# A change to a kernel

A Trainium2 kernel in raw Bass. Each change is traced through the code before it is run; then its result is given, and at the end why.

## The inputs

From the reference program:

~~~python
D_MODEL = 1024
BATCH = 1
SEQ = 256
DEPTH = 1
MEM_LEN = 256
N_BRANCH = 3
MIX_W = D_MODEL // 2
CONV_K = 3
SB_HEADS = 8
SB_HEAD_DIM = MIX_W // SB_HEADS
SB_BLOCK = 128
RET_HEADS = 4
RET_HEAD_DIM = MIX_W // RET_HEADS
RET_CHUNK = 128
XA_HEADS = 4
XA_HEAD_DIM = D_MODEL // XA_HEADS
D_FF = 4 * D_MODEL
ROPE_BASE = 10000.0
EPS = 1e-6
SPLIT_POINTS = tuple(MIX_W * i for i in range(1, 11))
IN_COLS = 10 * MIX_W + N_BRANCH * D_MODEL
DEPTH_2 = 2
N_A_LAYERS = DEPTH_2 // 2
N_B_LAYERS = DEPTH_2 - N_A_LAYERS
DN_ALPHA = (2 * DEPTH_2) ** 0.25
DN_BETA = (8 * DEPTH_2) ** -0.25
SSD_EXPAND = 2
SSD_D_INNER = SSD_EXPAND * D_MODEL
SSD_HEAD_DIM = 64
SSD_N_HEADS = SSD_D_INNER // SSD_HEAD_DIM
SSD_N_GROUPS = 8
SSD_HEADS_PER_GROUP = SSD_N_HEADS // SSD_N_GROUPS
SSD_D_STATE = 128
SSD_CONV = 4
SSD_CHUNK = 128
SSD_GN = SSD_N_GROUPS * SSD_D_STATE
SSD_CONV_DIM = SSD_D_INNER + 2 * SSD_GN
SSD_IN_DIM = 2 * SSD_D_INNER + 2 * SSD_GN + SSD_N_HEADS
SSD_DT_MIN = 0.001
def setup_inputs(seed=0):
    out = dict(first_inputs(seed))
    for name, value in second_inputs(seed + 1).items():
        if name != "x":
            out[name + "_2"] = value
    return out
def setup_inputs(seed=0):
    import zlib
    import numpy as np
    out = dict(_drawn_inputs(seed))
    spreads = {}
    factors = {'b_gate': 8.0,
     'conv_b': 5.17,
     'ret_norm_g': 8.0,
     'norm_xa_g': 8.0,
     'norm_mem_g': 8.0,
     'norm_mlp_g': 3.18,
     'ssd_conv_b_2': 5.761,
     'ssd_D_2': 3.034,
     'ssd_norm_g_2': 7.69,
     'kv_norm_g_2': 8.0,
     'q_norm_g_2': 8.0,
     'ffn_conv_b_2': 6.644}
    for name, (base, spread) in spreads.items():
        noise = np.random.default_rng([zlib.crc32(name.encode()), seed]).standard_normal(out[name].shape)
        drawn = base * np.exp(spread * noise) if base else spread * noise
        out[name] = __import__('jax').numpy.asarray(drawn.astype(out[name].dtype))
    for name, factor in factors.items():
        out[name] = (out[name] * factor).astype(out[name].dtype)
    return out
~~~

## The kernel

This version passes the check below. Parts that the changes do not touch are left out, as marked.

~~~python
import math
from contextlib import ExitStack
import concourse.bass as bass
import numpy as np
from concourse import mybir
F32 = mybir.dt.float32
F32R = mybir.dt.float32r
I32 = mybir.dt.int32
ALU = mybir.AluOpType
ACT = mybir.ActivationFunctionType
AX_X = mybir.AxisListType.X
P = 128
T = 256
NT = T // P
D = 1024
KD = D // P
MIX = D // 2
SB_HEADS, SB_DIM = 8, 64
RET_HEADS, RET_DIM = 4, 128
XA_HEADS, XA_DIM = 4, 256
D_FF = 4 * D
INNER = 2 * D
SSD_HEADS, SSD_P, SSD_GROUPS = 32, 64, 8
XBC = INNER + 2 * SSD_GROUPS * P
MLA_HEADS, NOPE, ROPE = 8, 128, 64
Q_RANK, KV_RANK = 384, 256
FFN = 2816
FFN_TILES = FFN // P
ALPHA = 4 ** 0.25
# ... lines 30 to 39 stand in the diff
    for h in range(SSD_HEADS):
        steps.append(("head", h))
        if h % 8 == 2 and h > 8:
            steps += [("none", 0), ("norm", h // 8 - 1)]
        if h % 8 == 3 and h > 8:
            steps += [("none", 0), ("yT", h // 8 - 1)]
    steps.append(("tail", SSD_HEADS))
# ... lines 47 to 53 stand in the diff
    c = np.zeros((P, C_END), np.float32)
    c[:, C_IDENT:C_TRI] = np.eye(P)
# ... lines 56 to 63 stand in the diff
    a[:, A_M3:A_D3] = np.concatenate([strict, np.ones((P, P)), strict], 1)
    gamma = np.log1p(-np.exp2(-5.0 - np.arange(RET_HEADS)))
    for h in range(RET_HEADS):
        rel = np.arange(T)[None, :] - i[:, None]
        decay = np.where(rel >= 0, np.exp(np.maximum(rel, 0) * gamma[h]), 0.0) * RET_DIM ** -0.5
        a[:, A_D3 + h * TRI:A_D3 + (h + 1) * TRI] = np.concatenate([decay, decay[:, :P]], 1)
    half = RET_DIM // 2
# ... lines 71 to 80 left out
        self.units, self.at = [], {}
        self.drains, self.fills = [0] * 8, [0] * 8
        self.use = {}
        self.turn, self.summed = 0, 0
    def unit(self, key, w, k0, kt, c0, n):
        assert key not in self.at, key
        self.at[key] = len(self.units)
        self.units.append((w.rearrange("(k p) n -> p k n", p=P)[:, k0:k0 + kt, c0:c0 + n], kt, n))
    def gemm(self, key, unit, bank=None):
        if bank is None:
            bank, self.turn = self.turn, (self.turn + 1) % 4
        assert key not in self.use, key
        self.use[key] = (bank, self.drains[bank], ("unit", self.at[unit]))
        self.drains[bank] += 1
    def small(self, key, bank):
        assert key not in self.use, key
        self.use[key] = (bank, self.drains[bank], ("fill", self.fills[bank]))
# ... lines 98 to 100 left out
        assert key not in self.use, key
        self.use[key] = (bank, self.drains[bank], (signal, value))
# ... lines 103 to 176 left out
    def quad(name, weights, kchunks, banks):
        for k in range(kchunks):
            for c in range(2):
                p.unit((name, k, c), weights, 4 * k, 4, 512 * c, 512)
        p.sums(name, [(name, kchunks - 1, c) for c in range(2)], banks)
# ... lines 182 to 206 left out
    def mlp_up(g):
        p.unit(("up", g), w["w_up"][0], 0, KD, 256 * g, 256)
        p.gemm(("up", g), ("up", g), g % 3)
    def mlp_down(g):
        p.unit(("down", g), w["w_down"][0], 2 * g, 2, 0, D)
# ... lines 212 to 260 left out
        up, down = w["ffn_up_2"][layer], w["ffn_down_2"][layer]
# ... lines 262 to 311 left out
def build(nc, w, out):
    plan_ = plan(w)
    use, at, units = plan_.use, plan_.at, plan_.units
    ctx = ExitStack()
    with ctx:
        def sb(name, shape, dt=F32):
            return ctx.enter_context(nc.sbuf_tensor(name, shape, dt))
        def sem(name):
            return ctx.enter_context(nc.semaphore(name))
        with ExitStack() as landing:
            raw = [landing.enter_context(nc.sbuf_tensor(f"raw{i}", [P, UNIT], F32)) for i in range(SLOTS)]
        wlo = [sb(f"wlo{i}", [P, UNIT], F32R) for i in range(SLOTS)]
        whi = [sb(f"whi{i}", [P, UNIT], F32R) for i in range(SLOTS)]
# ... lines 325 to 331 stand in the diff
        rows = sb("rows", [P, 4, D])
        xn = sb("xn", [P, NT, D])
# ... lines 334 to 348 stand in the diff
            n = int(np.prod(shape))
            assert off + n <= ARENA, (off, n)
# ... lines 351 to 354 left out
        ident, tri, mask3, invf = cst[:, C_IDENT:C_TRI], cst[:, C_TRI:C_MASK], cst[:, C_MASK:C_BIG], cst[:, C_INVF:C_END]
# ... lines 356 to 374 left out
        pvraw = room(S0, 5, P)
        memN = room(8320, NT, D)
        h1N = room(6272, NT, D)
        hN = room(10368, NT, D)
# ... lines 379 to 384 left out
        bcT, xsN, szN = room(0, 16, T), room(4096, NT, INNER), room(8192, NT, INNER)
# ... lines 386 to 389 left out
        dec = [room(14336 + TRI * b, TRI) for b in range(3)] + [crow[:, :]]
# ... lines 391 to 398 left out
        bank = [ctx.enter_context(nc.psum_tensor(f"bank{i}", [P, 512], F32)) for i in range(8)]
        landed = [sem(f"landed{i}") for i in range(SLOTS)]
        hi_split, lo_split = sem("hi_split"), sem("lo_split")
        unit_used = sem("unit_used")
        bank_summed = sem("bank_summed")
        filled = [sem(f"filled{i}") for i in range(8)]
        drained = [sem(f"drained{i}") for i in range(8)]
        x_in = [sem(f"x_in{t}") for t in range(NT)]
        ident_in = sem("ident_in")
        cst_in, cst_a_in, pv_in = sem("cst_in"), sem("cst_a_in"), sem("pv_in")
        mem_in, small_in, pos_in = sem("mem_in"), sem("small_in"), sem("pos_in")
        row_in = [sem(f"row_in{s}") for s in range(4)]
        act_step, dve_step = sem("act_step"), sem("dve_step")
        pool_step = sem("pool_step")
        x_hi = sem("x_hi")
# ... lines 414 to 426 stand in the diff
        def view(buf, kt, n):
            return buf[:, 0:kt * n].rearrange("p (k n) -> p k n", k=kt)
        def wait_bank(eng, key):
            b, _, (kind, n) = use[key]
            if kind == "unit":
                eng.wait_ge(unit_used, n + 1)
            elif kind == "fill":
                eng.wait_ge(filled[b], n + 1)
            else:
                eng.wait_ge({"sb_av": sb_av, "ssd_y": ssd_y, "m_o": m_o, "bank_summed": bank_summed}[kind], n)
            return bank[b]
        def wait_drained(eng, key):
            b, n, _ = use[key]
            eng.wait_ge(drained[b], n + 1)
# ... lines 441 to 449 left out
        def _(sp):
            x_tiles = w["x"][0].rearrange("(t p) n -> p t n", p=P)
            sp.dma_start(xn[:, 0, :], x_tiles[:, 0, :]).then_inc(x_in[0], 16)
            for u, (src, kt, n) in enumerate(units):
                if u >= SLOTS:
                    sp.wait_ge(unit_used, u - SLOTS + 1)
                sp.dma_start(view(raw[u % SLOTS], kt, n), src).then_inc(landed[u % SLOTS], 16)
# ... lines 457 to 463 stand in the diff
        def _(pool):
            def row(slot, vector, n=D):
                dst = rows[:, slot:slot + n // D, :].rearrange("p s n -> p (s n)")
                pool.dma_start(dst, vector.partition_broadcast(P)).then_inc(row_in[slot], 16)
            powers = [0]
            def rsqrt_tiles():
                for t in range(NT):
                    powers[0] += 1
                    pool.wait_ge(ms_ready, powers[0])
                    nc.gpsimd.tensor_tensor(rstd[:, t:t + 1], ms[:, t:t + 1], mhalf[:, t:t + 1], ALU.pow).then_inc(rstd_ready, 1)
            def rsqrt(n, first=0):
# ... lines 475 to 477 left out
                nc.gpsimd.tensor_tensor(rstd[:, c], ms[:, c], mhalf[:, c], ALU.pow).then_inc(rstd_ready, 1)
            def after_norm(n):
                pool.wait_ge(normed, 4 * (n + 1))
# ... lines 481 to 483 left out
            rsqrt_tiles()
            blocks = [(0, 0, w["ssd_conv_w_2"].rearrange("a j (c p) -> (a j c) p", p=P)),
                      (3, 8, w["ffn_conv_b_2"].rearrange("a (c p) -> (a c) p", p=P)),
# ... lines 487 to 493 stand in the diff
            for blk, r0, src in blocks:
                pool.dma_start(pvraw[r0:r0 + src.shape[0], blk, :], src).then_inc(pv_in, 16)
            pos = w["positions_2"][0].rearrange("(t p o) -> p t o", p=P, o=1)
            for t in range(NT):
                pool.dma_start(pos_i[:, t:t + 1], pos[:, t, :]).then_inc(pos_in, 16)
# ... lines 499 to 505 stand in the diff
            pool.dma_start(row_ret, w["ret_norm_g"][0].partition_broadcast(P)).then_inc(small_in, 16)
            rsqrt(8)
# ... lines 508 to 511 left out
            after_norm(0)
            row(0, w["final_g"])
            rsqrt_tiles()
# ... lines 515 to 535 stand in the diff
            rsqrt(2, 2)
            rsqrt_tiles()
            rsqrt_tiles()
        @block.scalar
        def _(act):
            A = nc.scalar.activation
            steps, parts, nxt = [0], [0], [0]
            def mark(ins):
                ins.then_inc(act_step, 1)
                steps[0] += 1
            def chain(ins):
                mark(ins)
                act.wait_ge(act_step, steps[0])
            def split(u):
                _, kt, n = units[u]
# ... lines 551 to 556 left out
            def part(dst, src):
                A(dst, src, ACT.Copy).then_inc(x_hi, 1)
                parts[0] += 1
            def part_bank(dst, key, n=2):
                part(dst, pair(wait_bank(act, key), n))
            def copy_bank(dst, key, src):
                b = wait_bank(act, key)
                A(dst, src(b), ACT.Copy).then_inc(drained[use[key][0]], 1)
            def xT_parts(name, dst):
                for j in range(4):
                    part_bank(dst[:, 2 * j:2 * j + 2, :], (name, j))
            act.dma_start(xn[:, 1, :], w["x"][0].rearrange("(t p) n -> p t n", p=P)[:, 1, :]).then_inc(x_in[1], 16)
            act.dma_start(ident, w["constants"][:, C_IDENT:C_TRI]).then_inc(ident_in, 16)
# ... lines 570 to 572 left out
            for name, dst in (("sq", sqT), ("sk", skT)):
                for j in range(2):
                    hi()
# ... lines 576 to 582 stand in the diff
            A(identr[:, :], ident, ACT.Copy).then_inc(cst_r, 1)
            A(bigr[:, :], cst[:, C_BIG:C_INVF], ACT.Copy).then_inc(cst_r, 1)
            act.wait_ge(sin_arg, 2)
            A(sinm[:, :, :], sinm[:, :, :], ACT.Sin).then_inc(sin_done, 1)
            A(cosm[:, :, :], cosm[:, :, :], ACT.Sin).then_inc(sin_done, 1)
# ... lines 588 to 662 left out
            for k in range(XA_HEADS + 3):
# ... lines 664 to 666 left out
                if 1 <= k <= XA_HEADS:
# ... lines 668 to 670 left out
                    for t in range(NT):
                        e = A(xp[i % 2][:, t, :], b[:, T * t:T * t + T], ACT.Exp, bias=nmx[:, i % 2, t:t + 1],
                              scale=XA_DIM ** -0.5, accum_out=rsum[:, i % 2, t:t + 1])
                    e.then_inc(drained[use[("xs", i)][0]], 1)
                if 2 <= k <= XA_HEADS + 1:
                    copy_bank(xpT[k % 2], ("xp", k - 2), pair)
                if k >= 3:
# ... lines 678 to 684 stand in the diff
                A(up_r[g % 3], pair(b), ACT.Relu).then_inc(drained[g % 3], 1)
                wait_drained(act, key)
                A(up_s[g % 3], up_r[g % 3], ACT.Square).then_inc(up_sq, 1)
                act.wait_ge(up_sq, g + 1)
                A(r_hi[:, 2 * (g % 3):2 * (g % 3) + 2, :], up_s[g % 3], ACT.Copy).then_inc(x_hi, 1)
# ... lines 690 to 708 left out
            for m in range(16):
# ... lines 710 to 717 left out
                for ct in range(2):
                    A(scv[m % 2][:, ct, :], b[:, T * ct:T * ct + T], ACT.Identity, scale=pv[:, 96 + tile + ct:97 + tile + ct],
                      bias=pv[:, 520 + tile + ct:521 + tile + ct])
                A(spad[m % 2][:, :, 3:3 + T], pair(b), ACT.Copy).then_inc(drained[use[key][0]], 1)
                if m == 0:
                    wait_drained(act, "dt")
                    chain(A(dtv[:, :, :], dtb[:, :, :], ACT.Abs))
                    chain(A(dtv[:, :, :], dtv[:, :, :], ACT.Exp, scale=-1.0))
                    A(dtv[:, :, :], dtv[:, :, :], ACT.Ln, bias=1.0).then_inc(dt_log, 1)
                    act.wait_ge(small_in, 96)
# ... lines 728 to 734 stand in the diff
            xs_copy(6)
            nc.scalar.preload_act_table_set("exp_and_others")
            for u in range(SSD_UNITS):
# ... lines 738 to 756 stand in the diff
                            tile = 4 * (h % 2) + 2 * j
                            if h >= 2:
                                act.wait_ge(unit_used, at[("so", h - 2, 1)] + 1)
# ... lines 760 to 762 left out
            def ffn_first(layer, g, x):
# ... lines 764 to 768 left out
                for ct in range(2):
                    tile = FFN_TILES * x + 2 * g + ct
                    wcol, bcol = 128 + 132 * layer + 88 + tile, 392 + 44 * layer + tile
                    A(fcv[p_][x][:, ct, :], b[:, T * ct:T * ct + T], ACT.Identity, scale=pv[:, wcol:wcol + 1],
                      bias=pv[:, bcol:bcol + 1])
# ... lines 774 to 846 left out
        def _(dve):
            V = nc.vector
            steps, parts, nxt, powers = [0], [0], [0], [0]
            def mark(ins):
                ins.then_inc(dve_step, 1)
                steps[0] += 1
            def chain(ins):
                mark(ins)
                dve.wait_ge(dve_step, steps[0])
# ... lines 856 to 865 left out
            def part(dst_lo, src, dst_hi):
                parts[0] += 1
                dve.wait_ge(x_hi, parts[0])
                return V.tensor_tensor(dst_lo, src, dst_hi.bitcast(F32), ALU.subtract)
# ... lines 870 to 872 left out
            def xT_parts(name, lo_, hi_):
                for j in range(4):
                    part_bank(lo_, hi_, (name, j), slice(2 * j, 2 * j + 2))
            def done(key):
                return drained[use[key][0]]
# ... lines 878 to 882 left out
            def inverse(n, eps, rms, first=0):
                dve.wait_ge(dve_step, steps[0])
                c = slice(first, first + n)
                if rms:
                    chain(V.tensor_tensor(msq[:, c], mv[:, c, 0], mv[:, c, 0], ALU.mult))
                    V.scalar_tensor_tensor(ms[:, c], msq[:, c], eps, mv[:, c, 1], ALU.add, ALU.add).then_inc(ms_ready, 1)
                else:
                    V.tensor_scalar(ms[:, c], mv[:, c, 1], eps, None, ALU.add).then_inc(ms_ready, 1)
                powers[0] += 1
                return powers[0]
            def wait_inverse(k):
                dve.wait_ge(rstd_ready, k)
            halves = (slice(0, 512), slice(512, D))
            def tile_inverse(t, eps, rms):
                dve.wait_ge(dve_step, steps[0])
                m, v = mv[:, t, 0:1], mv[:, t, 1:2]
                if rms:
                    chain(V.tensor_tensor(msq[:, t:t + 1], m, m, ALU.mult))
                    V.scalar_tensor_tensor(ms[:, t:t + 1], msq[:, t:t + 1], eps, v, ALU.add, ALU.add).then_inc(ms_ready, 1)
                else:
                    V.tensor_scalar(ms[:, t:t + 1], v, eps, None, ALU.add).then_inc(ms_ready, 1)
# ... lines 904 to 907 left out
            def rms_out(dst, src, slot, uses, last=NT - 1):
                dve.wait_ge(row_in[slot], 16 * uses)
                for t in range(NT):
                    wait_inverse(powers[0] - (NT - 1) + t)
# ... lines 912 to 925 stand in the diff
                    wait_drained(dve, key)
                    mark(V.bn_stats(bn[:, t, c, :], x_))
                    if c == 1:
                        dve.wait_ge(dve_step, steps[0])
                        mark(V.bn_aggr(mv[:, t, :], bn[:, t, 0:2, :]))
                        tile_inverse(t, eps, rms)
                        if after_tile is not None and t == 0:
                            after_tile()
            def layer_norm(name, gain, bias, alpha=ALPHA):
                def scale(t):
                    mark(V.scalar_tensor_tensor(xn[:, t, :], xn[:, t, :], mv[:, t, 0:1], rows[:, gain[0], :], ALU.subtract, ALU.mult))
                dve.wait_ge(row_in[gain[0]], 16 * gain[1])
                dve.wait_ge(row_in[bias[0]], 16 * bias[1])
                residual(name, LN_EPS, False, alpha, lambda: scale(0))
                for t in range(NT):
                    if t:
                        scale(t)
                    wait_inverse(powers[0] - (NT - 1) + t)
                    dve.wait_ge(dve_step, steps[0])
                    for c in halves:
                        V.scalar_tensor_tensor(xn[:, t, c], xn[:, t, c], rstd[:, t:t + 1], rows[:, bias[0], c], ALU.mult, ALU.add)\
                            .then_inc(normed, 1)
# ... lines 948 to 1118 left out
            for k in range(XA_HEADS + 3):
# ... lines 1120 to 1130 left out
                        V.tensor_scalar(xp[i % 2][:, t, :], xp[i % 2][:, t, :], rinv[:, i % 2, t:t + 1], None, ALU.mult)\
                            .then_inc(xa_p, 1)
                if k >= 3:
# ... lines 1134 to 1143 stand in the diff
                dve.wait_ge(x_hi, mlp_parts + g + 1)
                V.tensor_tensor(r_lo[:, s, :], up_s[g % 3], r_hi[:, s, :].bitcast(F32), ALU.subtract).then_inc(up_lo, 1)
            for g in range(2):
                lo()
                mlp_part(g)
            lo()
            for g in range(2, MLP_GROUPS):
                lo()
# ... lines 1152 to 1164 stand in the diff
                key = ("bc", m) if m < 8 else ("xc", m - 8)
# ... lines 1166 to 1184 stand in the diff
                        y = scv[m % 2][:, ct, :]
                        ins = V.scalar_tensor_tensor(y, spad[m % 2][:, ct, tap:tap + T], pv[:, 32 * tap + tile + ct:32 * tap + tile + ct + 1],
                                                     y, ALU.mult, ALU.add)
                        if tap:
                            mark(ins)
                    if tap:
                        dve.wait_ge(dve_step, steps[0])
                ins.then_inc(s_conv, 1)
                if m == 0:
                    b = wait_bank(dve, "dt")
                    V.tensor_tensor(dtb[:, :, :], b[:, 0:2 * SSD_HEADS].rearrange("p (t h) -> p t h", t=NT),
                                    row_dt[:, :].unsqueeze(1).to_broadcast([P, NT, SSD_HEADS]), ALU.add).then_inc(done("dt"), 1)
# ... lines 1197 to 1220 left out
            def gate(q):
                for t in range(NT):
                    y = yN[q % 2][:, t, :]
                    wait_drained(dve, ("y", q, t))
                    wait_drained(dve, ("zz", q, t))
                    mark(V.tensor_tensor(y, y, szN[:, t, MIX * q:MIX * q + MIX], ALU.mult))
            def group_stats(q):
                dve.wait_ge(dve_step, steps[0])
                groups = [(2 * t + g, yN[q % 2][:, t, 256 * g:256 * g + 256]) for t in range(NT) for g in range(2)]
                for i, y in groups:
                    mark(V.bn_stats(bn[:, i, 0, :], y))
# ... lines 1232 to 1238 stand in the diff
                gains = rows[:, 2:4, :].rearrange("p s n -> p (s n)")
                for t in range(NT):
# ... lines 1241 to 1245 left out
            prepare(0)
            for u in range(SSD_UNITS):
# ... lines 1248 to 1253 stand in the diff
                            add_sums(q - 1)
                        wait_drained(dve, ("row", h))
                        b = wait_bank(dve, ("CB", h // 4))
                        V.tensor_tensor(dec[h % 4], dec[h % 4], b[:, 0:TRI], ALU.mult)\
                            .then_inc(done(("CB", h // 4)) if h % 4 == 3 else s_w, 1)
# ... lines 1259 to 1275 left out
            def ffn_taps(layer, g, x):
                key = ("fu", layer, g, x)
                wait_drained(dve, key)
                for tap in (1, 0):
                    for ct in range(2):
# ... lines 1281 to 1283 left out
                        ins = V.scalar_tensor_tensor(y, fpad[g % 2][x][:, ct, tap:tap + T], pv[:, wcol:wcol + 1], y, ALU.mult, ALU.add)
# ... lines 1285 to 1353 left out
            for a in range(4):
# ... lines 1355 to 1357 left out
                cs = [c_[:, :, :].unsqueeze(2).to_broadcast([P, NT, 2, 32]) for c_ in (cosm, sinm)]
# ... lines 1359 to 1366 left out
            scale = (NOPE + ROPE) ** -0.5
            blocks = (slice(0, P), slice(P, TRI))
            for k in range(MLA_HEADS + 3):
                if k < MLA_HEADS:
                    b = wait_bank(dve, ("ms", k))
                    V.scalar_tensor_tensor(mss[k % 2], b[:, 0:TRI], scale, mask3, ALU.mult, ALU.add).then_inc(done(("ms", k)), 1)
# ... lines 1373 to 1382 left out
                if k >= 4 and k % 2 == 0:
                    j = (k - 4) // 2
                    part_bank(h_lo, h_hi, ("mo", j), slice(2 * j, 2 * j + 2))
            for _ in range(3):
                lo()
            layer_norm(lambda c, t: ("ao", c, t), (3, 2), (0, 4))
            ffn_pads()
            xT_parts("h7", h_lo, h_hi)
            lo()
            ffn(1)
            layer_norm(lambda c, t: ("ffn", 1, c, t), (1, 4), (2, 4))
        @block.tensor
        def _(pe):
            M = nc.tensor.matmul
            halves_normed = [0]
            def claim(key):
                b, n, _ = use[key]
                if n:
                    pe.wait_ge(drained[b], n)
                return bank[b]
            def fill(key):
                return filled[use[key][0]]
            def three(o, a_hi, a_lo, b_hi, b_lo, start, stop_):
                M(o, a_hi, b_hi, start=start, stop=False)
                M(o, a_hi, b_lo, start=False, stop=False)
                return M(o, a_lo, b_hi, start=False, stop=stop_)
            def weights(u):
                _, kt, n = units[u]
                pe.wait_ge(lo_split, u + 1)
                return view(whi[u % SLOTS], kt, n), view(wlo[u % SLOTS], kt, n), kt, n
            def b_unit(u, x_hi_, x_lo_, outs, tile0=0, ready=None):
                w_hi, w_lo, kt, n = weights(u)
                for c in range(n // P):
                    if c % 2 == 0:
                        b = outs(c // 2)
                    o = b[:, T * (c % 2):T * (c % 2) + T]
                    for k in range(kt):
                        if ready is not None and c == 0:
                            ready(tile0 + k)
                        cs = slice(P * c, P * c + P)
                        last = three(o, w_hi[:, k, cs], w_lo[:, k, cs], x_hi_[:, tile0 + k, :], x_lo_[:, tile0 + k, :], k == 0, k == kt - 1)
                last.then_inc(unit_used, 1)
# ... lines 1425 to 1449 left out
            def transpose_x(name, src):
                for t in range(NT):
                    for j in range(4):
                        if j % 2 == 0:
                            halves_normed[0] += 1
                            pe.wait_ge(normed, halves_normed[0])
                        b = claim((name, j)) if t == 0 else bank[use[(name, j)][0]]
                        for ct in range(2):
                            k = 2 * j + ct
                            last = nc.tensor.transpose(b[:, T * ct + P * t:T * ct + P * t + P], src[:, t, P * k:P * k + P], ident)
                        if t == 1:
                            last.then_inc(fill((name, j)), 1)
# ... lines 1462 to 1464 left out
            def xT_ready(name):
                def ready(tile):
                    if tile % 2 == 0:
                        wait_drained(pe, (name, tile // 2))
                return ready
            def one(key):
                return lambda j: claim(key)
            pe.wait_ge(ident_in, 16)
            transpose_x("h1", h1N)
            for name in ("sq", "sk"):
# ... lines 1475 to 1488 stand in the diff
            pe.wait_ge(cst_a_in, 16)
            for k in range(14):
# ... lines 1491 to 1494 left out
                if k < SB_HEADS:
# ... lines 1496 to 1498 left out
                    M(b[:, T:TRI], skT[r, hd, P:T], sqT[r, hd, P:T], start=True, stop=True).then_inc(fill(("z", k)), 1)
# ... lines 1500 to 1504 left out
                if 2 <= k <= SB_HEADS + 1:
# ... lines 1506 to 1512 left out
                    cs = slice(SB_DIM * i, SB_DIM * i + SB_DIM)
# ... lines 1514 to 1580 left out
            def quad(name, kchunks, x_hi_, x_lo_, tile_of, ready):
                banks = [[claim((name, c, t)) for t in range(NT)] for c in range(2)]
                for k in range(kchunks):
                    ready(k)
                    for c in range(2):
                        a_unit(at[(name, k, c)], x_hi_, x_lo_, tile_of(k), banks[c], k == 0, k == kchunks - 1, (k, c) == (kchunks - 1, 1))
# ... lines 1587 to 1596 left out
            for k in range(XA_HEADS + 3):
# ... lines 1598 to 1616 left out
                if k >= 3:
# ... lines 1618 to 1624 left out
                    for e in range(2):
                        for mt in range(2):
                            c = XA_DIM * i + P * e
                            last = M(b[:, T * e:T * e + T], vN[:, mt, c:c + P], xpT[i % 2][:, mt, :], start=mt == 0, stop=mt == 1)
                    last.then_inc(fill(("xo", i)), 1)
# ... lines 1630 to 1645 stand in the diff
            transpose_x("h4", xn)
            for j in range(8):
                b_unit(at[("bc", j)], h_hi, h_lo, one(("bc", j)), ready=None if j else xT_ready("h4"))
                if j == 0:
                    w_hi, w_lo, kt, n = weights(at["dt"])
# ... lines 1651 to 1655 left out
                    last.then_inc(unit_used, 1)
                if j == 4:
# ... lines 1658 to 1660 left out
                    for t in range(NT):
                        last = M(b[:, SSD_HEADS * t:SSD_HEADS * (t + 1)], tri, dta[:, t, :], start=True, stop=True)
                    last.then_inc(fill("cum"), 1)
                if j == 6:
# ... lines 1665 to 1671 stand in the diff
                b = claim(("xsN", j))
                for t in range(NT):
                    for ct in range(2):
                        last = nc.tensor.transpose(b[:, T * t + P * ct:T * t + P * ct + P], sxT[j % 2][:, ct, P * t:P * t + P], ident)
                last.then_inc(fill(("xsN", j)), 1)
            for j in range(8):
                b_unit(at[("xc", j)], h_hi, h_lo, one(("xc", j)))
# ... lines 1679 to 1692 stand in the diff
                    M(b[:, 0:T], bcT[:, g, 0:P], bcT[:, 8 + g, :], start=True, stop=True)
                    M(b[:, T:TRI], bcT[:, g, P:T], bcT[:, 8 + g, P:T], start=True, stop=True).then_inc(fill(("CB", g)), 1)
            def ssd_y_of(h):
                wait_w(pe, h)
                cs, xs = slice(SSD_P * (h % 8), SSD_P * (h % 8) + SSD_P), slice(SSD_P * h, SSD_P * h + SSD_P)
# ... lines 1698 to 1854 left out
~~~

## The check

Each version is built for the chip and then run in the instruction-level simulator with its race detector on. The run must end, and the outputs must be finite and agree with the reference within bounds. A version can fail by a data race, a semaphore race, a deadlock, NaN or inf, wrong values, a read of memory that it has not written, or a refusal by the build. The simulator fills memory that was never written with NaN and refuses most reads of bytes that still belong to an earlier tile. The race detector takes semaphore waits and drains, with what follows from them, as order. Queue order serves between TensorE's matmuls and transposes, except in the row-tile case below; on another engine it does not order a compute instruction's write after an earlier compute instruction's read, whatever the distance. It also counts as data races, when nothing orders them, two engines on one PSUM bank and 32-partition quadrant, reads included; two matmuls from different row tiles of one tiling mode into one bank and quadrant; and two Pool instructions in which different Q7 cores both read or both write the same 16 partitions, the cores being counted from each operand's start partition. A wait on an engine's compute instruction covers its earlier compute instructions. Most reads of SBUF or PSUM bytes last written under another tensor's name are refused, padding included.

## Change 1, to the kernel above

~~~diff
--- before.py
+++ after.py
@@ -30,10 +30,10 @@
 RMS_EPS, LN_EPS = 1e-6, 1e-5
 TRI = 3 * P
 SLOTS = 4
+G_MLP = 552
 UNIT = 2048
 MLP_GROUPS = D_FF // 256
 FFN_GROUPS = FFN // 256
-BIG = -(2.0 ** 100)
 SSD_UNITS, SSD_PER_UNIT = 16, 4
 def ssd_steps():
     steps = [("none", 0)] * SSD_PER_UNIT
@@ -47,7 +47,8 @@
     steps += [("none", 0)] * (SSD_PER_UNIT * (SSD_UNITS - 2) - 1 - len(steps)) + [("yT", 3)]
     return steps + [("none", 0)] * (SSD_PER_UNIT * 2)
 SSD_STEPS = ssd_steps()
-C_IDENT, C_TRI, C_MASK, C_BIG, C_INVF, C_END = 0, 128, 256, 640, 1024, 1056
+BIG = -(2.0 ** 100)
+C_IDENT, C_TRI, C_MASK, C_BIG, C_INVF, C_END = 0, 128, 256, 640, 768, 800
 A_M3, A_D3, A_COS, A_SIN, A_NEGU, A_NEG1, A_END = 0, 384, 1920, 2176, 2432, 2560, 2688
 def constants():
     i = np.arange(P)
@@ -56,8 +57,7 @@
     c[:, C_TRI:C_MASK] = i[:, None] <= i[None, :]
     hide = np.where(i[None, :] <= i[:, None], 0.0, -3e38)
     c[:, C_MASK:C_BIG] = np.concatenate([hide, np.zeros((P, P)), hide], 1)
-    big = np.where(i[:, None] <= i[None, :], 0.0, BIG)
-    c[:, C_BIG:C_INVF] = np.concatenate([big, np.zeros((P, P)), big], 1)
+    c[:, C_BIG:C_INVF] = np.where(i[:, None] <= i[None, :], 0.0, BIG)
     c[:, C_INVF:] = np.float32(1) / np.float32(10000.0) ** (np.arange(0, ROPE, 2, dtype=np.float32) / np.float32(ROPE))
     a = np.zeros((P, A_END), np.float32)
     strict = (i[:, None] < i[None, :]).astype(np.float32)
@@ -325,7 +325,8 @@
         h_hi, h_lo = sb("h_hi", [P, KD, T], F32R), sb("h_lo", [P, KD, T], F32R)
         r_hi, r_lo = sb("r_hi", [P, KD, T], F32R), sb("r_lo", [P, KD, T], F32R)
         cst = sb("cst", [P, C_END])
-        identr, bigr = sb("identr", [P, P], F32R), sb("bigr", [P, TRI], F32R)
+        identr, bigr = sb("identr", [P, P], F32R), sb("bigr", [P, P], F32R)
+        pick = sb("pick", [2 * SSD_HEADS, SSD_HEADS], F32R)
         pv = sb("pv", [P, 5 * P])
         row_dt, row_alog, row_d = sb("row_dt", [P, SSD_HEADS]), sb("row_alog", [P, SSD_HEADS]), sb("row_d", [P, SSD_HEADS])
         row_kv, row_q = sb("row_kv", [P, KV_RANK]), sb("row_q", [P, Q_RANK])
@@ -334,15 +335,16 @@
         bn = sb("bn", [P, 8, 2, 6])
         mv = sb("mv", [P, 8, 2])
         msq, ms, rstd, mhalf = (sb(n, [P, 8]) for n in ("msq", "ms", "rstd", "mhalf"))
+        inv_ms = sb("inv_ms", [P, NT])
         nmx, rsum, rinv = (sb(n, [P, 2, 2]) for n in ("nmx", "rsum", "rinv"))
         ang, turns = sb("ang", [P, NT, 32]), sb("turns", [P, NT, 32])
         pos_i, pos_f = sb("pos_i", [P, NT], I32), sb("pos_f", [P, NT])
         cosm, sinm = sb("cosm", [P, NT, 32]), sb("sinm", [P, NT, 32])
         dtv, dta, dtb = (sb(n, [P, NT, SSD_HEADS]) for n in ("dtv", "dta", "dtb"))
-        negcum = sb("negcum", [P, NT, SSD_HEADS])
+        negcum = sb("negcum", [P, NT, 2, SSD_HEADS])
         expa = sb("expa", [P, SSD_HEADS])
         crow = sb("crow", [P, TRI])
-        crow_hi, crow_lo = sb("crow_hi", [P, TRI], F32R), sb("crow_lo", [P, TRI], F32R)
+        crow2 = sb("crow2", [2 * SSD_HEADS, TRI], F32R)
         ARENA = 15500
         arena = sb("arena", [P, ARENA])
         def room(off, *shape):
@@ -414,13 +416,14 @@
         conv_lo, merged_lo, up_lo, f_lo, f_tap = (sem(n) for n in ("conv_lo", "merged_lo", "up_lo", "f_lo", "f_tap"))
         ms_ready, rstd_ready = sem("ms_ready"), sem("rstd_ready")
         normed = sem("normed")
-        cst_r = sem("cst_r")
+        cst_r, pick_ready = sem("cst_r"), sem("pick_ready")
         sb_ln, sb_l_ready, sb_exp, sb_a_ready, sb_av = (sem(n) for n in ("sb_ln", "sb_l_ready", "sb_exp", "sb_a_ready", "sb_av"))
         q_rot, rg_sig, ret_out, merged_done = (sem(n) for n in ("q_rot", "rg_sig", "ret_out", "merged_done"))
         xa_max, xa_p, up_sq = sem("xa_max"), sem("xa_p"), sem("up_sq")
         f_conv, f_silu, f_prod = (sem(n) for n in ("f_conv", "f_silu", "f_prod"))
         dt_log, dta_ready, cum_row = sem("dt_log"), sem("dta_ready"), sem("cum_row")
         s_conv, s_silu, xdt_ready, s_w, ssd_y, y_done = (sem(n) for n in ("s_conv", "s_silu", "xdt_ready", "s_w", "ssd_y", "y_done"))
+        z_tanh = sem("z_tanh")
         lat_ready, q_roped, m_max, m_exp, m_p, m_o = (sem(n) for n in ("lat_ready", "q_roped", "m_max", "m_exp", "m_p", "m_o"))
         sin_arg, sin_done, stored = (sem(n) for n in ("sin_arg", "sin_done", "stored"))
         block = ctx.enter_context(nc.Block())
@@ -457,7 +460,7 @@
             out_tiles = out[0].rearrange("(t p) n -> p t n", p=P)
             for t in range(NT):
                 for c in range(2):
-                    sp.wait_ge(normed, 4 * 8 + 2 * t + c + 1)
+                    sp.wait_ge(normed, 4 * 7 + 2 * t + c + 1)
                     sp.dma_start(out_tiles[:, t, 512 * c:512 * c + 512], xn[:, t, 512 * c:512 * c + 512]).then_inc(stored, 16)
             sp.wait_ge(stored, 64)
         @block.gpsimd
@@ -487,7 +490,8 @@
                       (4, 0, w["b_gate"].rearrange("a n (c p) -> (a n c) p", p=P)),
                       (4, 24, w["conv_w"].rearrange("a j (c p) -> (a j c) p", p=P)),
                       (4, 36, w["conv_b"].rearrange("a (c p) -> (a c) p", p=P)),
-                      (4, 40, w["ssd_conv_b_2"].rearrange("a (c p) -> (a c) p", p=P))]
+                      (4, 40, w["ssd_conv_b_2"].rearrange("a (c p) -> (a c) p", p=P)),
+                      (4, 72, w["norm_mlp_g"].rearrange("a (c p) -> (a c) p", p=P))]
             ffn_w = w["ffn_conv_w_2"].rearrange("a j (c p) -> (a j c) p", p=P)
             blocks += [(1, 0, ffn_w[0:P, :]), (2, 0, ffn_w[P:2 * P, :]), (3, 0, ffn_w[2 * P:264, :])]
             pool.dma_start(cst[:, C_TRI:], w["constants"][:, C_TRI:]).then_inc(cst_in, 16)
@@ -499,7 +503,6 @@
             pool.dma_start(ca, w["constants_mixers"]).then_inc(cst_a_in, 16)
             row(1, w["norm_mem_g"][0])
             row(2, w["norm_xa_g"][0])
-            row(3, w["norm_mlp_g"][0])
             for dst, src in ((row_dt, w["ssd_dt_bias_2"][0]), (row_alog, w["ssd_A_log_2"][0]), (row_d, w["ssd_D_2"][0]),
                              (row_kv, w["kv_norm_g_2"]), (row_q, w["q_norm_g_2"][0])):
                 pool.dma_start(dst[:, :], src.partition_broadcast(P)).then_inc(small_in, 16)
@@ -515,21 +518,20 @@
             after_norm(1)
             row(1, w["ln_mix_g_2"][0])
             rsqrt_tiles()
-            rsqrt_tiles()
+            after_norm(2)
+            row(2, w["ssd_norm_g_2"][0], INNER)
             after_norm(3)
-            row(2, w["ssd_norm_g_2"][0], INNER)
-            after_norm(4)
             row(0, w["ln_mix_b_2"][0])
             for _ in range(4):
                 rsqrt(4)
             rsqrt_tiles()
-            after_norm(5)
+            after_norm(4)
             row(1, w["ln_ffn_g_2"][0])
             row(2, w["ln_ffn_b_2"][0])
             row(3, w["ln_mix_g_2"][1])
             row(0, w["ln_mix_b_2"][1])
             rsqrt_tiles()
-            after_norm(6)
+            after_norm(5)
             row(1, w["ln_ffn_g_2"][1])
             row(2, w["ln_ffn_b_2"][1])
             rsqrt(2)
@@ -576,7 +578,7 @@
                     copy_bank(dst[:, 2 * j:2 * j + 2, :], (name, j), pair)
                     if (name, j) == ("sk", 1):
                         copy_bank(pv[:, 0:3 * P], "pv0", lambda b: b[:, 0:3 * P])
-                        copy_bank(pv[:, 3 * P:3 * P + 168], "pv1", lambda b: b[:, 0:168])
+                        copy_bank(pv[:, 3 * P:3 * P + 176], "pv1", lambda b: b[:, 0:176])
             hi()
             act.wait_ge(cst_in, 16)
             act.wait_ge(ident_in, 16)
@@ -678,7 +680,12 @@
                     part_bank(h_hi[:, 2 * (k - 3):2 * (k - 3) + 2, :], ("xo", k - 3))
             for _ in range(4):
                 hi()
-            xT_parts("h3", h_hi)
+            for j in range(4):
+                b = wait_bank(act, ("h3", j))
+                for ct in range(2):
+                    k = 2 * j + ct
+                    A(h_hi[:, k, :], b[:, T * ct:T * ct + T], ACT.Copy, scale=pv[:, G_MLP + k:G_MLP + k + 1]).then_inc(x_hi, 1)
+                    parts[0] += 1
             def mlp_group(g):
                 key = ("up", g)
                 b = wait_bank(act, key)
@@ -728,7 +735,7 @@
                     A(expa[:, :], row_alog[:, :], ACT.Exp).then_inc(dt_log, 1)
                 if m == 7:
                     act.wait_ge(cum_row, 1)
-                    part(crow_hi[:, :], crow[:, :])
+                    part(crow2[:, :], crow[0:2 * SSD_HEADS, :])
                 if m >= 10:
                     xs_copy(m - 10)
             ssd_silu(15)
@@ -738,19 +745,17 @@
                 for n, (what, h) in enumerate(SSD_STEPS[SSD_PER_UNIT * u:SSD_PER_UNIT * (u + 1)]):
                     if n == 1:
                         if u in (2, 4, 6, 8):
-                            nc.scalar.preload_act_table_set("silu_and_others")
                             for t in range(NT):
                                 key, c = ("zz", u // 2 - 1, t), MIX * (u // 2 - 1)
                                 b = wait_bank(act, key)
-                                A(szN[:, t, c:c + MIX], b[:, :], ACT.Silu).then_inc(drained[use[key][0]], 1)
-                            nc.scalar.preload_act_table_set("exp_and_others")
+                                A(szN[:, t, c:c + MIX], b[:, :], ACT.Tanh, scale=0.5).then_inc(z_tanh, 1)
                         hi()
                     if what == "head":
                         b = wait_bank(act, ("row", h))
                         if h >= 4:
                             act.wait_ge(ssd_y, h - 3)
-                        A(dec[h % 4][:, 0:T], b[:, 0:T], ACT.Exp, bias=negcum[:, 0, h:h + 1])
-                        A(dec[h % 4][:, T:TRI], b[:, T:TRI], ACT.Exp, bias=negcum[:, 1, h:h + 1])\
+                        A(dec[h % 4][:, 0:T], b[:, 0:T], ACT.Exp, bias=negcum[:, 0, 0, h:h + 1])
+                        A(dec[h % 4][:, T:TRI], b[:, T:TRI], ACT.Exp, bias=negcum[:, 1, 0, h:h + 1])\
                             .then_inc(drained[use[("row", h)][0]], 1)
                     if what == "yT":
                         for j in range(2):
@@ -912,14 +917,16 @@
                     for c in halves:
                         V.scalar_tensor_tensor(dst[:, t, c], src[:, t, c], rstd[:, t:t + 1], rows[:, slot, c], ALU.mult, ALU.mult)\
                             .then_inc(normed, 1)
-            def residual(name, eps, rms, alpha=None, after_tile=None):
+            def residual(name, eps, rms, alpha=None, after_tile=None, scale=None):
                 wide = use[name(0, 0)][2][0] == "bank_summed"
                 order = [(c, t) for t in range(NT) for c in range(2)] if wide else [(c, t) for c in range(2) for t in range(NT)]
                 for n, (c, t) in enumerate(order):
                     key = name(c, t)
                     b = wait_bank(dve, key)
                     x_ = xn[:, t, halves[c]]
-                    if alpha is None:
+                    if scale is not None:
+                        V.scalar_tensor_tensor(x_, b[:, :], scale[:, t:t + 1], x_, ALU.mult, ALU.add).then_inc(done(key), 1)
+                    elif alpha is None:
                         V.tensor_tensor(x_, x_, b[:, :], ALU.add).then_inc(done(key), 1)
                     else:
                         V.scalar_tensor_tensor(x_, x_, alpha, b[:, :], ALU.mult, ALU.add).then_inc(done(key), 1)
@@ -1134,10 +1141,40 @@
                     part_bank(h_lo, h_hi, ("xo", k - 3), slice(2 * (k - 3), 2 * (k - 3) + 2))
             for _ in range(3):
                 lo()
-            residual(lambda c, t: ("wxo", c, t), RMS_EPS, True)
-            rms_out(hN, xn, 3, 1)
-            xT_parts("h3", h_lo, h_hi)
+            def xa_sum(c):
+                for t in range(NT):
+                    key, x_ = ("wxo", c, t), xn[:, t, halves[c]]
+                    b = wait_bank(dve, key)
+                    V.tensor_tensor(x_, x_, b[:, :], ALU.add).then_inc(done(key), 1)
+            def xa_stats(c):
+                for t in range(NT):
+                    wait_drained(dve, ("wxo", c, t))
+                    mark(V.bn_stats(bn[:, t, c, :], xn[:, t, halves[c]]))
+            def raw_parts(j):
+                b = wait_bank(dve, ("h3", j))
+                for ct in range(2):
+                    k = 2 * j + ct
+                    parts[0] += 1
+                    dve.wait_ge(x_hi, parts[0])
+                    ins = V.scalar_tensor_tensor(h_lo[:, k, :], b[:, T * ct:T * ct + T], pv[:, G_MLP + k:G_MLP + k + 1],
+                                                 h_hi[:, k, :].bitcast(F32), ALU.mult, ALU.subtract)
+                ins.then_inc(done(("h3", j)), 1)
+            xa_sum(0)
+            raw_parts(0)
+            raw_parts(1)
+            xa_sum(1)
+            xa_stats(0)
+            raw_parts(2)
+            raw_parts(3)
             lo()
+            xa_stats(1)
+            dve.wait_ge(dve_step, steps[0])
+            for t in range(NT):
+                mark(V.bn_aggr(mv[:, t, :], bn[:, t, 0:2, :]))
+            dve.wait_ge(dve_step, steps[0])
+            chain(V.tensor_tensor(msq[:, 0:NT], mv[:, 0:NT, 0], mv[:, 0:NT, 0], ALU.mult))
+            chain(V.scalar_tensor_tensor(ms[:, 0:NT], msq[:, 0:NT], RMS_EPS, mv[:, 0:NT, 1], ALU.add, ALU.add))
+            chain(V.reciprocal(inv_ms[:, :], ms[:, 0:NT]))
             mlp_parts = parts[0]
             def mlp_part(g):
                 s = slice(2 * (g % 3), 2 * (g % 3) + 2)
@@ -1152,13 +1189,16 @@
                 mlp_part(g)
                 lo()
             parts[0] += MLP_GROUPS
-            residual(lambda c, t: ("mlp", c, t), RMS_EPS, True)
+            residual(lambda c, t: ("mlp", c, t), RMS_EPS, True, scale=inv_ms)
             rms_out(xn, xn, 0, 2)
             xT_parts("h4", h_lo, h_hi)
             lo()
             for b in range(2):
                 mark(V.memset(spad[b][:, :, 0:3], 0.0))
-            chain(V.memset(crow[:, :], 0.0))
+            H = SSD_HEADS
+            dve.wait_ge(ident_in, 16)
+            V.tensor_tensor(pick[:, :], ident[0:2 * H, 0:H], ident[0:2 * H, H:2 * H], ALU.add).then_inc(pick_ready, 1)
+            dve.wait_ge(dve_step, steps[0])
             lo()
             for m in range(16):
                 lo()
@@ -1166,19 +1206,21 @@
                 tile = 16 + 2 * m if m < 8 else 2 * (m - 8)
                 if m == 5:
                     b = wait_bank(dve, "cum")
-                    V.tensor_scalar(negcum[:, :, :], b[:, 0:2 * SSD_HEADS].rearrange("p (t h) -> p t h", t=NT), -1.0, None, ALU.mult)\
+                    sums = b[:, 0:2 * SSD_HEADS].rearrange("p (t h) -> p t h", t=NT)
+                    V.tensor_scalar(negcum[:, :, :, :], sums.unsqueeze(2).to_broadcast([P, NT, 2, SSD_HEADS]), -1.0, None, ALU.mult)\
                         .then_inc(done("cum"), 1)
                 if m == 7:
                     b = wait_bank(dve, "cumT")
-                    H = SSD_HEADS
-                    mark(V.tensor_scalar(crow[0:H, 0:P], b[0:H, 0:P], -1.0, None, ALU.mult))
-                    V.tensor_scalar(crow[0:H, 2 * P:TRI], b[0:H, P:2 * P], -1.0, None, ALU.mult).then_inc(done("cumT"), 1)
+                    H2 = 2 * SSD_HEADS
+                    mark(V.tensor_scalar(crow[0:H2, 0:P], b[0:H2, 0:P], -1.0, None, ALU.mult))
+                    V.tensor_scalar(crow[0:H2, 2 * P:TRI], b[0:H2, P:2 * P], -1.0, None, ALU.mult).then_inc(done("cumT"), 1)
                     dve.wait_ge(dve_step, steps[0])
                     wait_drained(dve, "cumT")
-                    V.tensor_scalar(crow[0:H, P:2 * P], crow[0:H, 2 * P:TRI], crow[0:H, P - 1:P], None, ALU.add).then_inc(cum_row, 1)
+                    V.tensor_scalar(crow[0:H2, P:2 * P], crow[0:H2, 2 * P:TRI], crow[0:H2, P - 1:P], None, ALU.add).then_inc(cum_row, 1)
                 if m == 8:
                     dve.wait_ge(cum_row, 1)
-                    part(crow_lo[:, :], crow[:, :], crow_hi[:, :]).then_inc(cum_row, 1)
+                    low = slice(SSD_HEADS, 2 * SSD_HEADS)
+                    part(crow2[low, :], crow[low, :], crow2[low, :]).then_inc(cum_row, 1)
                 wait_drained(dve, key)
                 for tap in (2, 1, 0):
                     for ct in range(2):
@@ -1232,7 +1274,7 @@
                 dve.wait_ge(dve_step, steps[0])
                 for i, y in groups:
                     mark(V.bn_aggr(mv[:, i, :], bn[:, i, 0:1, :]))
-                return inverse(4, LN_EPS, True)
+                return inverse(4, 4 * LN_EPS, True)
             def group_norm(q, k):
                 dve.wait_ge(row_in[2], 32)
                 wait_inverse(k)
@@ -1248,6 +1290,12 @@
                 for n, (what, h) in enumerate(SSD_STEPS[SSD_PER_UNIT * u:SSD_PER_UNIT * (u + 1)]):
                     if n == 3 and u < SSD_UNITS - 1:
                         lo()
+                    if n == 2 and u in (2, 4, 6, 8):
+                        for t in range(NT):
+                            key, c = ("zz", u // 2 - 1, t), MIX * (u // 2 - 1)
+                            dve.wait_ge(z_tanh, u - 2 + t + 1)
+                            s = szN[:, t, c:c + MIX]
+                            V.scalar_tensor_tensor(s, s, 1.0, bank[use[key][0]][:, :], ALU.add, ALU.mult).then_inc(done(key), 1)
                     q = h // 8
                     if what == "head":
                         if h > 8 and h % 8 == 1:
@@ -1475,14 +1523,14 @@
                 for j in range(2):
                     b_unit(at[(name, j)], h_hi, h_lo, one((name, j)), ready=xT_ready("h1") if (name, j) == ("sq", 0) else None)
                     if (name, j) == ("sk", 1):
-                        pe.wait_ge(pv_in, 144)
+                        pe.wait_ge(pv_in, 160)
                         b = claim("pv0")
                         for blk in range(3):
                             last = nc.tensor.transpose(b[:, P * blk:P * blk + P], pvraw[:, blk, :], ident)
                         last.then_inc(fill("pv0"), 1)
                         b = claim("pv1")
                         nc.tensor.transpose(b[:, 0:96], pvraw[0:96, 3, :], ident[0:96, 0:96])
-                        nc.tensor.transpose(b[:, 96:168], pvraw[0:72, 4, :], ident[0:72, 0:72]).then_inc(fill("pv1"), 1)
+                        nc.tensor.transpose(b[:, 96:176], pvraw[0:80, 4, :], ident[0:80, 0:80]).then_inc(fill("pv1"), 1)
             banks = [claim(("sv", t)) for t in range(NT)]
             for k in range(2):
                 a_unit(at[("sv", k)], h_hi, h_lo, 4 * k, banks, k == 0, k == 1)
@@ -1630,16 +1678,53 @@
             def xo_ready(k):
                 wait_drained(pe, ("xo", 2 * k))
                 wait_drained(pe, ("xo", 2 * k + 1))
-            quad("wxo", 2, h_hi, h_lo, lambda k: 4 * k, xo_ready)
-            transpose_x("h3", hN)
-            mlp_banks = [[claim(("mlp", c, t)) for t in range(NT)] for c in range(2)]
+            h3_banks = []
+            def raw_transpose(c, t):
+                wait_drained(pe, ("wxo", c, t))
+                if t == 0:
+                    h3_banks[2 * c:] = [claim(("h3", 2 * c)), claim(("h3", 2 * c + 1))]
+                for j in (2 * c, 2 * c + 1):
+                    for ct in range(2):
+                        k = 2 * j + ct
+                        last = nc.tensor.transpose(h3_banks[j][:, T * ct + P * t:T * ct + P * t + P], xn[:, t, P * k:P * k + P], ident)
+                    if t == 1:
+                        last.then_inc(fill(("h3", j)), 1)
+            def first_half_raw(n):
+                if n in (1, 2):
+                    raw_transpose(0, n - 1)
+            wxo = [[claim(("wxo", c, t)) for t in range(NT)] for c in range(2)]
+            for k in range(2):
+                xo_ready(k)
+                for c in range(2):
+                    a_unit(at[("wxo", k, c)], h_hi, h_lo, 4 * k, wxo[c], k == 0, k == 1, (k, c) == (1, 1),
+                           between=first_half_raw if (k, c) == (1, 1) else None)
+            raw_transpose(1, 0)
+            def mlp_first():
+                w_hi, w_lo, kt, n = weights(at[("up", 0)])
+                b = claim(("up", 0))
+                for half in range(2):
+                    for c in range(2):
+                        for k in range(4 * half, 4 * half + 4):
+                            if c == 0 and k % 2 == 0:
+                                wait_drained(pe, ("h3", k // 2))
+                            cs = slice(P * c, P * c + P)
+                            last = three(b[:, T * c:T * c + T], w_hi[:, k, cs], w_lo[:, k, cs], h_hi[:, k, :], h_lo[:, k, :], k == 0, k == kt - 1)
+                        if (half, c) == (0, 0):
+                            raw_transpose(1, 1)
+                last.then_inc(unit_used, 1)
             def mlp_up(g):
-                b_unit(at[("up", g)], h_hi, h_lo, one(("up", g)), ready=xT_ready("h3") if g == 0 else None)
+                if g == 0:
+                    mlp_first()
+                else:
+                    b_unit(at[("up", g)], h_hi, h_lo, one(("up", g)))
             def mlp_down(g):
                 pe.wait_ge(up_lo, g + 1)
                 wide_unit(at[("down", g)], r_hi, r_lo, 2 * (g % 3), mlp_banks, g == 0, g == MLP_GROUPS - 1, g == MLP_GROUPS - 1)
             mlp_up(0)
-            for g in range(1, MLP_GROUPS):
+            mlp_up(1)
+            mlp_banks = [[claim(("mlp", c, t)) for t in range(NT)] for c in range(2)]
+            mlp_down(0)
+            for g in range(2, MLP_GROUPS):
                 mlp_up(g)
                 mlp_down(g - 1)
             mlp_down(MLP_GROUPS - 1)
@@ -1665,7 +1750,7 @@
                     wait_drained(pe, "cum")
                     b = claim("cumT")
                     for t in range(NT):
-                        last = nc.tensor.transpose(b[0:SSD_HEADS, P * t:P * t + P], negcum[:, t, :], ident)
+                        last = nc.tensor.transpose(b[0:2 * SSD_HEADS, P * t:P * t + P], negcum[:, t, :, :].rearrange("p a h -> p (a h)"), ident)
                     last.then_inc(fill("cumT"), 1)
             def xs_transpose(j):
                 pe.wait_ge(s_silu, 9 + j)
@@ -1679,14 +1764,15 @@
                 if j >= 1:
                     xs_transpose(j - 1)
             pe.wait_ge(cst_r, 2)
+            pe.wait_ge(pick_ready, 1)
             pe.wait_ge(cum_row, 2)
             y_banks, so_banks = [], []
             def ssd_row(h):
                 b = claim(("row", h))
-                pick = identr[:, h:h + 1].to_broadcast([P, P])
-                M(b[:, 0:TRI], pick, crow_hi[:, :], start=True, stop=False)
-                M(b[:, 0:TRI], pick, crow_lo[:, :], start=False, stop=False)
-                M(b[:, 0:TRI], identr[:, :], bigr[:, :], start=False, stop=True).then_inc(fill(("row", h)), 1)
+                diagonal = b[:, 0:2 * T].rearrange("p (a t) -> p a t", a=2)[:, :, 0:P]
+                M(b[:, 0:TRI], pick[:, h:h + 1].to_broadcast([2 * SSD_HEADS, P]), crow2[:, :], start=True, stop=False)
+                M(diagonal, identr[:, :], bigr[:, :].unsqueeze(1).to_broadcast([P, 2, P]), start=False, stop=True)\
+                    .then_inc(fill(("row", h)), 1)
                 if h % 4 == 0:
                     g = h // 4
                     b = claim(("CB", g))
~~~

### Trace

1. Diff inventory, in order.
 - BIG moves. C_BIG:C_INVF shrinks to 640:768 and C_END becomes 800. G_MLP = 552 is new.
 - Buffers: `bigr` [128,128], new `pick` [64,32] F32R, `inv_ms` [128,2], `negcum` [128,2,2,32], `crow2` [64,384] replacing crow_hi/crow_lo.
 - Semaphores: `pick_ready` and `z_tanh`.
 - SP: the store wait becomes 4*7.
 - Pool: a pv block for norm_mlp_g, `row(3, w["norm_mlp_g"][0])` removed, one `rsqrt_tiles()` removed, after_norm numbers renumbered.
 - ACT: pv1 copy of 176 columns, h3 parts scaled by gain, crow2 part, Tanh in place of Silu, new negcum index.
 - DVE: `residual(scale=)`, xa_sum/xa_stats/raw_parts, inv_ms, pick, cum and cumT at double height, 4*eps, z gating.
 - PE: pv_in wait 160, raw transposes of xn, `mlp_first`, later claim of the mlp banks, two-matmul ssd_row.

2. Constants. BIG is defined before `constants()`. The slice 640:768 is 128 wide, matching the [128,128] np.where and `bigr`. INVF is 768:800, 32 wide. Pool's `cst[:, C_TRI:]` load covers both. Widths agree.

3. The pv table. Block 4 gains rows 72..79 from norm_mlp_g (1024/128 = 8 rows). Its transpose lands at bank columns 96:176, and the copy puts them at pv 384+96 = 480 onward, so row 72 is column 552 = G_MLP. Column 520 for ssd_conv_b (row 40) is unchanged. One more DMA takes pv_in from 144 to 160, which PE waits for. Rows 0..79 are all written (24+12+4+32+8). This closes.

4. MLP mathematics. relu(g·x·r·W)² equals r²·relu(g·x·W)², and r² = 1/(mean² + var + eps). `ms` is that sum, and `inv_ms` is its reciprocal per token, the token being on the partition of `xn` and of the mlp banks. `scalar_tensor_tensor(x_, b, scale[:, t:t+1], x_, mult, add)` gives x + b·r². It has one PSUM tensor input, which is legal. The steps msq, ms and inv_ms are each chained by dve_step. Values hold.

5. h3 parts. ACT writes h_hi[k] = g·b and increments x_hi once per k, eight in all. raw_parts increments parts[0] eight times, each with a wait, and writes g·b − h_hi. PE reads after the drain of each h3 key through `wait_drained(pe, ("h3", ...))`, which is raw_parts' one increment. Raw transposes read xn after `wait_drained(pe, ("wxo", c, t))`, signalled by xa_sum's add. xn is next rewritten in the mlp residual, long after up units consumed h3. No race follows from printed lines. The plan's bank order for h3 and mlp is omitted.

6. pick and crow2. pick[k,h] = ident[k,h] + ident[k,h+32], so it is 1 at k = h and at k = h+32. negcum holds two copies, thus the 64-row transpose gives equal rows h and h+32. ACT writes crow2 rows 0:64 rounded, and DVE then replaces rows 32:64 by crow − crow2 after its x_hi wait. Row sum = hi + lo. crow columns 0:128, 256:384 and 128:256 are all written for 64 rows, so the removed memset leaves no unwritten byte read. dec[3] aliases crow; ACT writes it at h = 3 after a row bank that PE filled after `cum_row` 2, so the earlier readers are done. PE also waits pick_ready.

7. ssd_row. `diagonal` is columns 0:128 and 256:384 of one bank. The first matmul with start covers 0:384, and the second adds BIG on the two diagonal blocks. The middle block formerly got zeros. The K=64 and K=128 products both start at row 0, and the two row tiles are not different tiles of one mode. Sound.

8. Gate. (tanh(z/2)+1)·z = 2·silu(z); the doubled y has mean square ×4, and eps became 4·LN_EPS, so the norm cancels it. z_tanh: u=2 waits 1,2 and u=8 waits 7,8, of eight increments. Good.

9. normed counts. Removing the h3 rms_out drops four increments. SP's 4*8 becomes 4*7, and after_norm(4,5,6) become 3,4,5. `after_norm(2)` before the ssd_norm_g load covers the norm_xa_g reader of slot 2. Pool's rsqrt_tiles and DVE's ms_ready increments each lose one pair. Consistent.

10. Row semaphores: does each wait still match the number of `row` calls? Each `row(slot, ...)` gives 16 on row_in[slot].
 - Slot 1: norm_mem_g, ln_mix_g[0], ln_ffn_g[0], ln_ffn_g[1] makes four, matching `(1, 4)` at the end.
 - Slot 2: norm_xa_g, ssd_norm_g, ln_ffn_b[0], ln_ffn_b[1] makes four, matching `(2, 4)`, with group_norm's 32 at the second.
 - Slot 3 before: norm_mlp_g (wait `rms_out(hN, xn, 3, 1)`) and ln_mix_g[1], matched by `layer_norm(lambda c, t: ("ao", c, t), (3, 2), (0, 4))`. ssd_norm_g spans slots 2 and 3 but signals only row_in[2].
 - Slot 3 after: norm_mlp_g is gone and only ln_mix_g[1] remains, so row_in[3] ends at 16.

11. The layer_norm line is printed and no hunk alters it. It executes `dve.wait_ge(row_in[gain[0]], 16 * gain[1])` = row_in[3] ≥ 32. Could an omitted Pool line supply another `row(3, ...)`? Before the change the counts (3,1) for norm_mlp_g and (3,2) for ln_mix_g[1] name first and second loads; a third load elsewhere would have let one of those waits pass on the wrong vector. So 32 is never reached. DVE stops at the last mix norm, `normed` stays short, and Pool, PE and SP (needing more than 28) wait behind it.

12. Ranking. The arithmetic and orders of the new MLP, SSD and gate code hold as printed. The unmet row_in[3] wait comes on every schedule, so the forecast is a hang in the second layer's attention norm.

Verdict before the run: it deadlocks (chance of passing: 4 in 100).

### Result

The version failed with a data race.

~~~text
PsumBankConflict: PSUM bank conflict (core 0): DVE READ(bank4) and the earlier Activation READ(bank4) both use PSUM bank 4, partitions 0-31, and nothing orders them: the earlier instruction is Activation instruction #197 and engine DVE is only synchronized with Activation instructions through #196.
Prior Instruction I-949 : ACT Activation out=[dt.float32r@h_hi_set+256:[[2048, 128], [1, 256]]] in=[dt.float32@bank4_set+256:[[512, 128], [1, 256]], 0, dt.float32@pv_set+553:[[640, 128], [1, 1]], 0] func=ActivationFunctionType.Copy  update:S[x_hi]++1
Current Instruction I-2719 : DVE TensorScalarPtr wait:S[x_hi]>=27 out=[dt.float32r@h_lo_set:[[2048, 128], [1, 256]]] in=[dt.float32@bank4_set:[[512, 128], [1, 256]], dt.float32@pv_set+552:[[640, 128], [1, 1]], dt.float32@h_hi_set:[[2048, 128], [1, 256]]] op0=AluOpType.mult reverse0=False op1=AluOpType.subtract reverse1=False apply_transpose=False is_tensor_scalar_addr=False is_scalar_tensor_tensor=True is_tensor_tensor_scan=False negate_second_output=False 
~~~

## Trying a fix

The current instruction is the first DVE subtract of `raw_parts(0)`: bank4 columns 0:256, gain column 552. Its wait is x_hi>=27. The prior one is ACT's second Copy from bank4, columns 256:512, gain column 553. ACT increments `x_hi` after each half, so 27 counts only the first half (#196), while #197 may still read the bank. Change 1 set this off by splitting one copy per bank into two but advancing `parts[0]` per half. The repair lets both ACT reads finish before DVE's first read. Advancing by two before one wait per bank supplies that and keeps the total of eight. Separately, steps 10 and 11 find that `row_in[3]` ends at 16 against 32; the removed slot 3 load makes `(3, 1)` the matching count.

~~~diff
--- before.py
+++ after.py
@@ -1153,8 +1153,8 @@
             def raw_parts(j):
                 b = wait_bank(dve, ("h3", j))
+                parts[0] += 2
+                dve.wait_ge(x_hi, parts[0])
                 for ct in range(2):
                     k = 2 * j + ct
-                    parts[0] += 1
-                    dve.wait_ge(x_hi, parts[0])
                     ins = V.scalar_tensor_tensor(h_lo[:, k, :], b[:, T * ct:T * ct + T], pv[:, G_MLP + k:G_MLP + k + 1],
                                                  h_hi[:, k, :].bitcast(F32), ALU.mult, ALU.subtract)
@@ -1434,5 +1434,5 @@
             for _ in range(3):
                 lo()
-            layer_norm(lambda c, t: ("ao", c, t), (3, 2), (0, 4))
+            layer_norm(lambda c, t: ("ao", c, t), (3, 1), (0, 4))
             ffn_pads()
             xT_parts("h7", h_lo, h_hi)
~~~

For j = 0 the wait becomes 28, so both Copies from bank4 are finished before DVE reads it; the other three banks follow alike, and later `x_hi` counts are unchanged. ACT needs nothing from DVE between the two halves, so no new cycle arises. The slot 3 wait becomes reachable. The remaining risk is a later fault hidden by the early stop, likely in the left-out bank order or weight-split lead around `mlp_first`. Chance of passing: 77 in 100.

The patched version stopped with an error in the simulator.

~~~text
RuntimeError: I-7076: start=True matmul into bank0 clears the has_written bits of its PSUM bank on partitions 0-127 while an accumulation group is still open there (no stop=True yet): that group's next start=False matmul would overwrite its partial sums instead of accumulating
~~~

### A second try, on top of the first

The race of the first try is gone; a fault that it hid now shows. The message names bank0, partitions 0-127, but not the code line. `mlp_up` claims bank g % 3, so up 0 is in bank 0. `mlp_first` runs c = 0 for k 0 to 3 without a stop, then c = 1, k = 0 with start=True in the same bank. That clears the bits of the first group, whose k = 4 would overwrite its sums. Change 1 brought in this half-by-half order. The repair finishes c = 0 before c = 1 starts and puts `raw_transpose(1, 1)` before k = 4, in another bank. In `ssd_row` the matmul that carries stop writes only the diagonal blocks, and the patch rewrites that as well. Each block there becomes a closed group.

~~~diff
--- before.py
+++ after.py
@@ -1703,13 +1703,12 @@
                 w_hi, w_lo, kt, n = weights(at[("up", 0)])
                 b = claim(("up", 0))
-                for half in range(2):
-                    for c in range(2):
-                        for k in range(4 * half, 4 * half + 4):
-                            if c == 0 and k % 2 == 0:
-                                wait_drained(pe, ("h3", k // 2))
-                            cs = slice(P * c, P * c + P)
-                            last = three(b[:, T * c:T * c + T], w_hi[:, k, cs], w_lo[:, k, cs], h_hi[:, k, :], h_lo[:, k, :], k == 0, k == kt - 1)
-                        if (half, c) == (0, 0):
+                for c in range(2):
+                    for k in range(kt):
+                        if (c, k) == (0, 4):
                             raw_transpose(1, 1)
+                        if c == 0 and k % 2 == 0:
+                            wait_drained(pe, ("h3", k // 2))
+                        cs = slice(P * c, P * c + P)
+                        last = three(b[:, T * c:T * c + T], w_hi[:, k, cs], w_lo[:, k, cs], h_hi[:, k, :], h_lo[:, k, :], k == 0, k == kt - 1)
                 last.then_inc(unit_used, 1)
             def mlp_up(g):
@@ -1770,8 +1769,9 @@
             def ssd_row(h):
                 b = claim(("row", h))
-                diagonal = b[:, 0:2 * T].rearrange("p (a t) -> p a t", a=2)[:, :, 0:P]
-                M(b[:, 0:TRI], pick[:, h:h + 1].to_broadcast([2 * SSD_HEADS, P]), crow2[:, :], start=True, stop=False)
-                M(diagonal, identr[:, :], bigr[:, :].unsqueeze(1).to_broadcast([P, 2, P]), start=False, stop=True)\
-                    .then_inc(fill(("row", h)), 1)
+                picked = pick[:, h:h + 1].to_broadcast([2 * SSD_HEADS, P])
+                for c in (0, T):
+                    M(b[:, c:c + P], picked, crow2[:, c:c + P], start=True, stop=False)
+                    M(b[:, c:c + P], identr[:, :], bigr[:, :], start=False, stop=True)
+                M(b[:, P:T], picked, crow2[:, P:T], start=True, stop=True).then_inc(fill(("row", h)), 1)
                 if h % 4 == 0:
                     g = h // 4
~~~

Each group in up 0 now closes before the next start in its bank, with the same products and one `unit_used` increment. The transposes still precede the waits on h3 2 and 3, so no cycle arises. In `ssd_row` all 384 columns are written and closed before the single fill. The PSUM message should go. What remains is a later fault in the SSD or gate code, or in left-out lines, that the early stops have hidden. Chance of passing: 77 in 100.

The patched version passed the check.

The last run confirms both repairs together, in the simulator and not on a chip: the patch cures the bank race and the cleared bits. It gives up the first half of c = 1 ahead of the waits on h3 2 and 3, and the two-matmul `ssd_row`, now five. No message concerned `ssd_row`, no run tested that hunk or `(3, 1)` alone, and "in another bank" rests on left-out lines of the plan.

## Why change 1 failed

The rule that decides the race, given by the check, is one bank and one 32-partition quadrant, reads included, even where the columns are disjoint. Before the change ACT's `part_bank` made one activation over the pair with one increment, so DVE's wait covered ACT's only read.

The second fault has another rule: a matmul with start clears the written-bits of its whole bank on the quadrants that it writes. Before the change `b_unit` took each `c` over all `k`, so no group was open when the next one in the bank started.

A chip would be exposed too. The Trainium skill's PSUM page measured ScalarE-read against VectorE-read, disjoint columns included, raising `PSUM_COLLISION` and mostly returning wrong data where the accesses overlap. The same page gives wrong sums and no error for the cleared bits. It also says that the stop flag has no observable effect on hardware, so which columns the matmul with stop writes in `ssd_row` would not change a chip's result.

The trace in hindsight. Step 5 went wrong. It counted eight increments against eight waits ("in all", "each with a wait") and followed only `h_hi`, the drains that PE waits for and the accesses to `xn`, so its "No race follows from printed lines" is false. It never asked what ACT still reads from `b` once the first increment passes; two `A(...)` calls on one `b` beside a wait inside `for ct in range(2)` showed it.

Steps 10 and 11 found a real fault: `(3, 2)` asks 32 of `row_in[3]`, which ends at 16. It stands later in the program, so the race is met first; the hang itself is not run, and the count of 16 takes it that no left-out Pool line loads slot 3. The patched version has `(3, 1)`.

Step 12's claim that the orders of the new MLP hold is also false. Step 4's algebra is right, but it does not look at the order of the matmuls. `mlp_first` interleaved two groups in one bank with start at `k == 0`, so the start for c = 1 cleared the bits that c = 0 needed at k = 4. No step quoted that loop. The second run stopped at such a start in bank0; the wrong sum itself is not run. The patched version finishes c = 0 before c = 1 starts.

To carry over. When one activation over a PSUM bank is split into several with an increment each, check that the other engine's accesses to the same bank and quadrants are ordered against every one of them, not only against the one whose output it uses; one wait for the last before the first access is the simple way. When a matmul loop is split so that two column groups of one bank interleave, check that no matmul with start comes while another group is still open there; to finish one group before the next starts is the simple way.
